# A change to a kernel

A Trainium2 kernel in raw Bass. Each change is traced through the code before it is run; then its result is given, and at the end why.

## The inputs

From the reference program:

~~~python
D_MODEL = 1024
BATCH = 1
SEQ = 1024
DEPTH = 2
DEC_BATCH = 1
DEC_SEQ = 32
PAST_LEN = 512
CHUNK = 64
QBLOCK = 128
HEAD_DIM = 64
ROPE_THETA = 10000.0
EPS = 1e-6
NEG = -1e30
A_HEADS = 4
A_KV_HEADS = 2
A_GROUP = A_HEADS // A_KV_HEADS
WINDOW = 128
B_HEADS = 4
B_SUB = HEAD_DIM // 2
C_HEADS = 4
C_NOPE = 64
C_ROPE = 32
C_QK = C_NOPE + C_ROPE
C_V = 64
C_Q_RANK = 256
C_KV_RANK = 128
M_HEADS = 4
N_MEM = 256
D_FF = 2816
CONV_W = 3
MIX_WIDTH = A_HEADS * HEAD_DIM + B_HEADS * HEAD_DIM + C_HEADS * C_V + M_HEADS * HEAD_DIM
IN_SIZES = (A_HEADS * HEAD_DIM, A_KV_HEADS * HEAD_DIM, A_KV_HEADS * HEAD_DIM,
            2 * B_HEADS * B_SUB, 2 * B_HEADS * B_SUB, B_HEADS * HEAD_DIM,
            C_Q_RANK, C_KV_RANK, C_ROPE, M_HEADS * HEAD_DIM)
IN_COLS = sum(IN_SIZES)
kernel_name = "hybrid_stream_encoder_step"
~~~

The reference program's inputs, by name, type and shape:

~~~text
x_prompt: float32 [1, 1024, 1024]
x_sample: float32 [1, 32, 1024]
cache_a_k: float32 [2, 1, 128, 2, 64]
cache_a_v: float32 [2, 1, 128, 2, 64]
cache_b_k: float32 [2, 1, 512, 8, 32]
cache_b_v: float32 [2, 1, 512, 4, 64]
cache_c_kv: float32 [2, 1, 512, 128]
cache_c_pe: float32 [2, 1, 512, 32]
cache_mem_k: float32 [2, 1, 256, 4, 64]
cache_mem_v: float32 [2, 1, 256, 4, 64]
state_conv: float32 [2, 1, 2, 5632]
mem_prompt: float32 [1, 256, 1024]
norm1_g: float32 [2, 1024]
w_in: float32 [2, 1024, 1952]
a_qn_g: float32 [2, 64]
a_kn_g: float32 [2, 64]
a_sinks: float32 [2, 4]
b_qn_g: float32 [2, 32]
b_kn_g: float32 [2, 32]
b_lambda: float32 [2, 4, 32]
b_subln_g: float32 [2, 64]
c_cq_g: float32 [2, 256]
c_ckv_g: float32 [2, 128]
c_wuq: float32 [2, 256, 384]
c_wukv: float32 [2, 128, 512]
c_qn_g: float32 [2, 96]
c_kn_g: float32 [2, 96]
m_norm_g: float32 [2, 1024]
m_wkv: float32 [2, 1024, 512]
m_qn_g: float32 [2, 64]
m_kn_g: float32 [2, 64]
w_o: float32 [2, 1024, 1024]
norm2_g: float32 [2, 1024]
f_win: float32 [2, 1024, 5632]
f_conv_w: float32 [2, 3, 5632]
f_conv_b: float32 [2, 5632]
f_wout: float32 [2, 2816, 1024]
~~~

## The kernel

This version passes the check below. Parts that the changes do not touch are left out, as marked.

~~~python
import concourse.bass as bass
from concourse import mybir
F32 = mybir.dt.float32
F32R = mybir.dt.float32r
ALU = mybir.AluOpType
ACT = mybir.ActivationFunctionType
AX = mybir.AxisListType
P = 128
DEPTH, D, SEQ, DEC, PAST = 2, 1024, 1024, 32, 512
KC = D // P
T = SEQ + DEC
PT_TILES = SEQ // P
# ... lines 13 to 23 left out
PW = 256
def build_program(nc, I, O, consts):
    nc_alloc = nc.alloc_sbuf_tensor_at
    base0 = 16512
    R_C = base0
    R_H = R_C + 11520
    R_X = R_H + 2 * KC * T * 4
    R_Q = R_X + KC * T * 4
    R_V = R_Q + KC * T * 4
    R_W = R_V + 13 * 256 * 4
    R_END = 229344
    names = [0]
    class Region:
        def __init__(self, start, end):
            self.at, self.end = start, end
        def take(self, name, shape, dtype=F32):
            n = 4
            for s in shape[1:]:
                n *= s
            names[0] += 1
            t = nc_alloc(f"{name}_{names[0]}", list(shape), dtype, offset=self.at)
            self.at += (n + 31) // 32 * 32
            assert self.at <= self.end, (name, self.at - self.end)
            return t
    class Regions:
        def __init__(self, *regions):
            self.regions = regions
        def take(self, name, shape, dtype=F32):
            n = 4
            for s in shape[1:]:
                n *= s
            for r in self.regions:
                if r.at + (n + 31) // 32 * 32 <= r.end:
                    return r.take(name, shape, dtype)
            raise AssertionError(name)
    rc = Region(R_C, R_H)
    ident = rc.take("ident", [P, P])
# ... lines 61 to 63 left out
    cols = rc.take("cols", [P, 3, P])
# ... lines 65 to 75 left out
    h_hi = rh.take("h_hi", [P, KC, T], F32R)
    h_lo = rh.take("h_lo", [P, KC, T], F32R)
    x_t = Region(R_X, R_Q).take("x_t", [P, KC, T])
# ... lines 79 to 95 left out
    R_W2 = R_W + 5120
    kb_s = Region(R_W + 24576, R_END).take("kb_s", [P, 8, PAST + DEC], F32R)
    kc_s = Region(R_W2, R_END).take("kc_s", [P, 8, PAST + DEC], F32R)
    ps = nc.alloc_psum_tensor("ps", [P, 8, 512], F32)
    x_spill = nc.dram_tensor("x_spill", [P, KC * T], F32, kind="Internal").ap()
    o_dram = nc.dram_tensor("o_spill", [KC * P, T], F32, kind="Internal").ap()
    o_tok_dram = nc.dram_tensor("o_tok_spill", [T, 512], F32, kind="Internal").ap()
    all_sems = []
    def sem(name):
        all_sems.append(nc.alloc_semaphore(name))
        return all_sems[-1]
    class S:
        w_loaded0 = sem("w_loaded0")
# ... lines 109 to 111 left out
        small_loaded = sem("small_loaded")
        data_loaded0 = sem("data_loaded0")
        data_loaded1 = sem("data_loaded1")
        out0 = sem("out0")
        out1 = sem("out1")
        out2 = sem("out2")
        out3 = sem("out3")
        hi_done = sem("hi_done")
        lo_done = sem("lo_done")
# ... lines 121 to 127 left out
        loads_done = sem("loads_done")
# ... lines 129 to 150 left out
        norm_hi = sem("norm_hi")
# ... lines 152 to 157 stand in the diff
        cols_turned = sem("cols_turned")
        cols_copied = sem("cols_copied")
# ... lines 160 to 176 left out
        act_hi = sem("act_hi")
        act_lo = sem("act_lo")
# ... lines 179 to 198 left out
    def setup():
# ... lines 200 to 203 left out
        with nc.Block() as block:
# ... lines 205 to 231 left out
            def _(act):
                for n, (k, g) in enumerate(groups):
# ... lines 234 to 236 left out
                    if g == 2:
# ... lines 238 to 240 left out
                        act.activation(sq[:, k % 2, :], x_t[:, k, :], ACT.Square).then_inc(S.sq_done, 1)
# ... lines 242 to 259 left out
    class FirstNorm:
        NROW = (112, 88, 89)
        MEAN_STEP = 32
        def __init__(self, layer):
            w = Region(R_Q + 16 * T, R_V)
# ... lines 265 to 270 stand in the diff
            self.lexp = w.take("lexp", [P, 2])
            self.mem = w.take("mem", [P, 2, D])
            self.mem_sq = w.take("mem_sq", [P, D])
            self.mss = w.take("mss", [P, 2])
            self.mrt = w.take("mrt", [P, 2])
            self.mri = w.take("mri", [P, 2])
            self.e_mem = w.take("e_mem", [P, 2])
            self.roots = w.take("roots", [P, TILES])
            self.mem_t = Region(R_V + 4 * T, R_W).take("mem_t", [P, KC, NMEM])
        def sync(self, sp, weights, gains):
# ... lines 281 to 292 stand in the diff
        def sync_rest(self, sp):
# ... lines 294 to 308 left out
            sp.wait_ge(S.norm_hi, KC)
            sp.wait_ge(S.norm_lo, KC)
        def columns(self, pe, n):
            pe.wait_ge(S.par_loaded, 5 * 16) if n == 0 else pe.wait_ge(S.rest_loaded, 9 * 16)
            if n:
                pe.wait_ge(S.mem_copied, KC - 2 + 2 * (n - 1))
            r = self.NROW[n]
            pe.transpose(ps[:, (2, 2, 3)[n], 0:r], self.rows[0:r, n, :], ident[0:r, 0:r]).then_inc(S.cols_turned, 1)
        def tensor(self, pe):
            for t in range(TILES):
                r = tile_rows(t)
# ... lines 320 to 328 stand in the diff
                pe.wait_ge(S.norm_eps, 2)
# ... lines 330 to 336 left out
        def tensor_rest(self, pe):
            for n in (1, 2):
                self.columns(pe, n)
# ... lines 340 to 361 stand in the diff
                for t in range(2):
# ... lines 363 to 367 left out
            for k in range(4 * n, 4 * n + 4):
                act.wait_ge(S.mem_turned, k // 2 + 1)
                act.mul(self.mem_t[:, k, :], ps[:, 2 + (k // 2) % 2, (k % 2) * NMEM:(k % 2 + 1) * NMEM],
                        cols[:, 0, 104 + k:105 + k]).then_inc(S.mem_copied, 1)
        def scalar_rest(self, act):
            for n in (1, 2):
                act.wait_ge(S.cols_turned, n + 1)
                act.copy(cols[:, n, 0:self.NROW[n]], ps[:, (2, 2, 3)[n], 0:self.NROW[n]]).then_inc(S.cols_copied, 1)
# ... lines 376 to 378 left out
        def vector(self, dve, split_part):
            dve.wait_ge(S.norm_root, 2)
            for r, t0, t1 in ((P, 0, PT_TILES), (DEC, PT_TILES, TILES)):
# ... lines 382 to 388 stand in the diff
                self.low(dve, 2 * kk + 1)
# ... lines 390 to 395 left out
        def vector_rest(self, dve, link):
            dve.wait_ge(S.rest_loaded, 9 * 16)
            dve.wait_ge(S.cols_copied, 3)
# ... lines 399 to 418 left out
    class Piece:
        def __init__(self, p):
            self.product, self.zw, self.w_col, self.over_w = p["product"], p["zw"], p["w_col"], p["over_w"]
            self.copies, self.zsw, self.H, self.hd = p["copies"], p["zsw"], p["H"], p["hd"]
            self.rope_half, self.rope_first, self.rope_extra = p["rope_half"], p["rope_first"], p["rope_extra"]
            self.gain, self.cached, self.raw, self.stack, self.to = p["gain"], p["cached"], p["raw"], p["stack"], p["to"]
            self.res_out, self.v_out, self.placed = p["res_out"], p["v_out"], p["placed"]
            self.steps, self.n_el, self.computed, self.nblk, self.bw = p["steps"], p["n_el"], p["computed"], p["nblk"], p["bw"]
            self.gain_t, self.scale = None, p["scale"]
            self.late_gain, self.shared = p["late_gain"], p["shared"]
            self.eps = p["eps"] if self.w_col is None else e_tok
# ... lines 430 to 438 left out
    class Stage:
        def __init__(self, **parts):
            self.sync, self.tensor, self.scalar = parts["sync"], parts["tensor"], parts["scalar"]
            self.vector, self.gpsimd, self.hooks = parts["vector"], parts["gpsimd"], parts["hooks"]
    def pieces_stage(layer, pieces, start, loads=(), late_loads=(), norm=None, order=None, over_results=None, results_size=0,
                     joint=None, work=None, gains=None):
        w = Region(start, R_END)
        w_hi = w.take("w_hi", [P, KC, PW], F32R)
        w_lo = w.take("w_lo", [P, KC, PW], F32R)
        w_raw = Region(start + KC * PW * 4, R_END).take("w_raw", [P, KC, PW])
        w = work or w
        stage = w.take("stage", [P, 4, 2, PW])
# ... lines 451 to 476 left out
        G = order or [(p, s) for p in pieces for s in range(len(p.steps))]
        NG = len(G)
        at = {(id(p), s): g for g, (p, s) in enumerate(G)}
# ... lines 480 to 517 left out
        w_sem = (S.w_loaded0, S.w_loaded1, S.w_loaded2, S.w_loaded3)
# ... lines 519 to 572 left out
        if True:
# ... lines 574 to 719 left out
                def split(p):
                    n = w_pieces.index(p)
                    for kk in range(4):
                        act.wait_ge(w_sem[kk], 16 * (n + 1))
                        act.copy(w_hi[:, 2 * kk:2 * kk + 2, :], stage[:, kk, :, :]).then_inc(S.hi_done, 1)
# ... lines 725 to 813 left out
                def high(g):
                    p, s = G[g]
                    if not p.splits:
                        return
                    if p.cached is None:
                        act.wait_ge(S.res_done, n_i[g] + 1)
                    elif s == 0 and late_loads:
                        act.wait_ge(S.data_loaded0, 16 * len(late_loads))
                    src, hi, lo = split_views(g)
                    act.copy(hi, src).then_inc(S.act_hi, 1)
# ... lines 824 to 847 left out
            def vector(dve):
# ... lines 849 to 856 left out
                def split(p):
                    n = w_pieces.index(p)
                    for kk in range(4):
                        dve.wait_ge(S.hi_done, 4 * n + kk + 1)
                        dve.tensor_tensor(w_lo[:, 2 * kk:2 * kk + 2, :], stage[:, kk, :, :],
                                          w_hi[:, 2 * kk:2 * kk + 2, :].bitcast(F32), ALU.subtract).then_inc(S.lo_done, 1)
# ... lines 863 to 948 left out
                def low(g):
                    p, s = G[g]
                    if not p.splits:
                        return
                    dve.wait_ge(S.act_hi, f_i[g] + 1)
                    if p.normed:
                        dve.wait_ge(S.res_done, n_i[g] + 1)
                    elif s == 0 and late_loads:
                        dve.wait_ge(S.data_loaded0, 16 * len(late_loads))
                    src, hi, lo = split_views(g)
                    dve.tensor_tensor(lo, src, hi.bitcast(F32), ALU.subtract).then_inc(S.fin_done, 1)
# ... lines 960 to 1025 left out
    def frames(p_out, s_out, layer, pat="h d"):
        def f(t0, nt):
# ... lines 1028 to 1030 left out
            o = s_out[layer, 0]
# ... lines 1032 to 1038 stand in the diff
        nm = w.take("nm", [P, 4, 4])
# ... lines 1040 to 1098 left out
        if True:
            def tensor(pe):
# ... lines 1101 to 1121 left out
                def turn(p):
# ... lines 1123 to 1128 left out
                    sg = segs(j)
# ... lines 1130 to 1138 left out
                def values(p):
# ... lines 1140 to 1144 left out
                    sg = segs(j)
# ... lines 1146 to 1183 left out
            def vector(dve):
# ... lines 1185 to 1248 left out
                for j in range(NJ):
# ... lines 1250 to 1253 left out
                    if p < NPV and pv_jobs[p] == j:
                        p += 1
                        if p >= 4:
# ... lines 1257 to 1262 stand in the diff
                for j in range(NJ):
# ... lines 1264 to 1269 left out
            def scalar(act):
# ... lines 1271 to 1289 left out
                def turned_copy(p):
                    j = pv_jobs[p]
                    r = jobs[j]["rows"]
                    sg = segs(j)
# ... lines 1294 to 1304 left out
                for j in range(NJ + 1):
                    if j + 1 < NJ:
# ... lines 1307 to 1312 stand in the diff
                            take_out(act, p - 2)
# ... lines 1314 to 1317 left out
            def sync(sp):
                if nxt:
                    nxt.hooks["gains"](sp)
# ... lines 1321 to 1326 stand in the diff
                        sp.wait_ge(S.o_copied, 4 * n + 4)
                        sp.dma_start(o_tok_dram[t * P:t * P + r, tok:tok + 256], osb[0:r, n % 4, :]).then_inc(o_sem[n % 4], 16)
                    return
                for p in range(NPV):
                    jb = jobs[pv_jobs[p]]
                    sp.wait_ge(S.o_copied, p + 1)
                    for (row, nrow, col, ncol, src) in jb["out"]:
                        sp.dma_start(o_dram[row:row + nrow, col:col + ncol], src(osb[:, p % 4, :])).then_inc(o_sem[p % 4], 16)
# ... lines 1335 to 1340 stand in the diff
            @block.sync
            def _(sp):
                st.sync(sp)
                if "sync_end" in st.hooks:
                    st.hooks["sync_end"](sp)
            @block.tensor
            def _(pe):
                st.tensor(pe)
            @block.scalar
            def _(act):
                st.scalar(act)
            @block.vector
            def _(dve):
                st.vector(dve)
            @block.gpsimd
            def _(pool):
                st.gpsimd(pool)
        end_of_block()
# ... lines 1359 to 1470 left out
        return pieces_stage(layer, [bq, bk, bv, cached], R_W, order=order + [(bv, 4)], over_results=kb_s, results_size=17408,
                     joint=FOUR_HEADS, gains=Region(R_GAIN, R_END),
                     loads=[(v_big[:, 8:12, :], I["cache_b_v"][layer, 0].rearrange("(t p) h d -> p t (h d)", p=P))],
                     late_loads=[(kc[:, :, :], I["cache_b_k"][layer, 0].rearrange("(t p) h d -> p t (h d)", p=P))])
# ... lines 1475 to 1518 left out
    def pieces_c(layer):
# ... lines 1520 to 1568 left out
        return pieces_stage(layer, pieces, R_W2, order=order, joint=FOUR_HEADS,
            loads=[(w_uq[:, :, :], I["c_wuq"][layer].rearrange("(k p) n -> p k n", p=P))],
# ... lines 1571 to 1588 stand in the diff
        b_rt = w.take("b_rt", [P, TILES, 4])
        b_ri = w.take("b_ri", [P, TILES, 4])
        sq = Region(R_V + 4 * T, R_W).take("x_sq", [P, 2, T])
        w = Region(R_W, R_END)
        stage = w.take("stage", [P, 2, KC, P])
        w_hi = w.take("w_hi", [P, 3, KC, P], F32R)
        w_lo = w.take("w_lo", [P, 3, KC, P], F32R)
        o_tok = w.take("o_tok", [P, TILES, 512])
        order = [0, 1, 6, 7, 4, 5, 2, 3]
        by_feature = [0, 1, 6, 7]
# ... lines 1599 to 1605 stand in the diff
            n = 512 if part < 2 else DEC
            return k, slice(512 * part, 512 * part + n), ps[:, 6 + u % 2, 0:n]
        with nc.Block() as block:
            @block.sync
# ... lines 1610 to 1646 stand in the diff
                    if k < 4:
# ... lines 1648 to 1662 stand in the diff
                    unit_high(u)
# ... lines 1664 to 1666 left out
                for m in range(KC):
                    if m + 3 < KC:
                        split_w(m + 3)
                    act.wait_ge(S.x_added, m + 1)
# ... lines 1671 to 1686 stand in the diff
                    if k < 4:
                        dve.scalar_tensor_tensor(h_lo[:, k, c], src, subln_c[:, 0:1], h_hi[:, k, c].bitcast(F32),
                                                 ALU.mult, ALU.subtract).then_inc(S.tr_low, 1)
                    else:
# ... lines 1691 to 1706 stand in the diff
                for rows, tiles in b_parts:
# ... lines 1708 to 1725 left out
                for m in range(KC):
# ... lines 1727 to 1729 left out
                    xm = x_t[:, m, :].rearrange("p (b c) -> p b c", c=BAND)
                    s0 = 3 * (m % 2)
# ... lines 1732 to 1737 stand in the diff
                def chunk(m, n, k):
                    return dense(pe, w_hi[:, m % 3, k, :], w_lo[:, m % 3, k, :], k, n == 0, n == KC - 1,
                                 h_hi[:, k, :], h_lo[:, k, :], 3 * (m % 2))
                def turn_unit(u):
# ... lines 1742 to 1744 left out
                    else:
                        pe.wait_ge(S.small_loaded, 32)
# ... lines 1747 to 1749 left out
                    for t in (range(4 * part, 4 * part + 4) if part < 2 else [PT_TILES]):
                        r = tile_rows(t)
# ... lines 1752 to 1760 stand in the diff
                    first = chunk(0, n, k)
# ... lines 1762 to 1766 left out
                    if n == 0:
                        pe.wait_ge(S.act_lo, 2)
# ... lines 1769 to 1772 left out
                for m in range(2, KC):
                    pe.wait_ge(S.act_lo, m + 1)
                    pe.wait_ge(S.x_added, m - 1)
                    for n, k in enumerate(order):
                        last = chunk(m, n, k)
                    last.then_inc(S.down_done, 1)
        end_of_block()
    UPC = 2 + SEQ + 2 + DEC
    def ffn_block(layer):
        w = Region(R_Q, R_V)
        act_hi = w.take("act_hi", [P, 2, 2, T], F32R)
        act_lo = w.take("act_lo", [P, 2, 2, T], F32R)
        w = Region(R_W, R_END)
        stage = w.take("stage", [P, 2, 1024])
        w_hi = w.take("w_hi", [P, 3, 1024], F32R)
        w_lo = w.take("w_lo", [P, 3, 1024], F32R)
        up = w.take("up", [P, 2, UPC + 32])
        cv = w.take("cv", [P, 2, UPC - 2])
        up_flat = up[:, :, :].rearrange("p b c -> p (b c)")
        sq = up_flat[:, 0:2 * T].rearrange("p (b c) -> p b c", c=T)
        st_t = w.take("st_t", [2 * FC * 2, 2, P])
        w = Region(R_V + 4 * T, R_W)
        prod = w.take("prod", [P, T])
# ... lines 1796 to 1798 left out
        w_sem = (S.w_loaded0, S.w_loaded1)
        win = I["f_win"][layer].rearrange("(k p) (s m c) -> s m p k c", p=P, s=2, c=P)
        wout = I["f_wout"][layer].rearrange("(m p) n -> m p n", p=P)
        def base(i):
            return 6 * i - 2
        def kind(i):
            return "first" if isinstance(i, int) and i == 0 else "later"
        def units(i):
            if kind(i) == "first":
                return range(4)
            if isinstance(i, int) and i == FG:
                return range(4, 6)
# ... lines 1811 to 1820 stand in the diff
            if p < len(js):
                eng_split(i, js[p])
            elif not (isinstance(i, int) and i == FG):
                nxt = i + 1
                js2 = list(units(nxt))
                q = p - len(js)
                if q < len(js2):
                    eng_split(nxt, js2[q])
        with nc.Block() as block:
            @block.sync
# ... lines 1831 to 1838 stand in the diff
                    else:
                        src = wout[2 * (i - 1) + j - 4]
                        dst = stage[:, sg, :]
                    sp.dma_start(dst, src).then_inc(w_sem[sg], 16)
# ... lines 1843 to 1867 left out
            @block.tensor
# ... lines 1869 to 1875 stand in the diff
                            pe.wait_ge(S.up_copied, 4 * i - 1 + j)
                            if not (isinstance(i, int) and i == 1):
# ... lines 1878 to 1880 left out
                    for k in range(KC):
                        last = dense(pe, w_hi[:, ws, k * P:(k + 1) * P], w_lo[:, ws, k * P:(k + 1) * P], k, k == 0, k == KC - 1,
                                     h_hi[:, k, :], h_lo[:, k, :], 3 * (j % 2))
                    last.then_inc(S.up_done, 1)
                def down(i, par):
# ... lines 1886 to 1892 stand in the diff
                                pe.wait_ge(S.up_copied, 4 * i + 3 + m)
# ... lines 1894 to 1908 left out
                def mean(b):
                    pe.matmul(ps[:, mean_banks[b], 0:BAND], mean_w[:, :], sumsq[:, b * BAND:(b + 1) * BAND],
# ... lines 1911 to 1925 stand in the diff
# ... lines 1926 to 1931 left out
                for half in range(2):
                    if half == 0:
                        pe.wait_ge(S.st_saved, 4 * FG)
                    last = pe.transpose(ps[0:4 * FC, 6 + half, 0:P], conv_st[:, half, :, :].rearrange("p r c -> p (r c)"), ident[:, :])
                last.then_inc(S.tr_done, 1)
            @block.scalar
            def _(act):
# ... lines 1939 to 1945 stand in the diff
                    elif j == 0:
                        if isinstance(i, int) and i == FG:
                            raise AssertionError
                        if isinstance(i, int) and i == 1:
                            act.wait_ge(S.up_done, 2)
                        else:
                            act.wait_ge(S.up_done, 4 * i)
                    elif j in (1, 2):
                        if isinstance(i, int) and i == 1:
                            act.wait_ge(S.up_done, 2 + j)
                        else:
                            act.wait_ge(S.down_done, 8 * (i - 1))
                    elif j == 3:
                        act.wait_ge(S.up_done, 4 * i + 1)
                    elif isinstance(i, int) and i == FG:
                        act.wait_ge(S.up_done, 4 * FG) if j == 4 else act.wait_ge(S.down_done, 8 * (FG - 1))
                    else:
                        act.wait_ge(S.up_done, 4 * i + j - 2)
                    act.copy(w_hi[:, ws, :], stage[:, sg, :]).then_inc(S.hi_done, 1)
                def chunk(i, j):
# ... lines 1966 to 1976 left out
                    act.activation(cv[:, b, :], up[:, b, 2:UPC], ACT.Identity, scale=cols[:, 1, bass.ds(c, 1)],
                                   bias=cols[:, 1, bass.ds(c + 2 * FC, 1)]).then_inc(S.conv_init, 1)
# ... lines 1979 to 1981 left out
                def high(i, par, j):
                    q = j // 2
                    act.wait_ge(S.prod_done, 2 * i + q + 1)
                    if not (isinstance(i, int) and i < 2):
                        act.wait_ge(S.down_done, 8 * (i - 1))
                    act.copy(act_hi[:, par, q, :], prod[:, :]).then_inc(S.act_hi, 1)
# ... lines 1988 to 1997 left out
                def high_x(k):
                    act.mul(h_hi[:, k, :], x_t[:, k, :], cols[:, 0, gain0 + k:gain0 + k + 1]).then_inc(S.norm_hi, 1)
                def root(b):
                    act.wait_ge(S.norm_mean, b + 1)
# ... lines 2002 to 2009 stand in the diff
# ... lines 2010 to 2020 left out
                for m in range(KC):
# ... lines 2022 to 2026 left out
                    act.activation(sq[:, m % 2, :], x_t[:, m, :], ACT.Square).then_inc(S.sq_done, 1)
                act.wait_ge(S.tr_done, 1)
                act.copy(st_t[:, :, :], ps[0:4 * FC, 6:8, 0:P]).then_inc(S.tr_copied, 1)
            @block.vector
# ... lines 2031 to 2037 stand in the diff
# ... lines 2038 to 2056 left out
                def multiply(i, j):
# ... lines 2058 to 2060 left out
                    if not (kind(i) == "first" and q == 0):
                        dve.wait_ge(S.act_lo, 2 * i + q)
                    dve.tensor_tensor(prod[:, 0:SEQ], cv[:, 0, 0:SEQ], cv[:, 1, 0:SEQ], ALU.mult)
                    dve.tensor_tensor(prod[:, SEQ:T], cv[:, 0, SEQ + 2:UPC - 2], cv[:, 1, SEQ + 2:UPC - 2], ALU.mult).then_inc(S.prod_done, 1)
                def low(i, par, j):
                    q = j // 2
                    dve.wait_ge(S.act_hi, 2 * i + q + 1)
                    dve.tensor_tensor(act_lo[:, par, q, :], prod[:, :], act_hi[:, par, q, :].bitcast(F32), ALU.subtract).then_inc(S.act_lo, 1)
                def add(i, m):
# ... lines 2070 to 2072 left out
                    dve.tensor_tensor(xm, ps[:, s0:s0 + 3, 0:BAND], xm, ALU.add).then_inc(S.x_added, 1)
                def body(i, par):
# ... lines 2075 to 2087 left out
                    if kind(i) != "first":
# ... lines 2089 to 2092 left out
                        ahead(i, 5, split)
                def low_x(k):
# ... lines 2095 to 2104 stand in the diff
                dve.wait_ge(S.norm_inv, 1)
# ... lines 2106 to 2119 left out
    def finish():
        w = Region(R_Q, R_END)
        yo = w.take("yo", [P, 2, D])
        with nc.Block() as block:
# ... lines 2124 to 2135 left out
            def _(act):
                for t in range(TILES):
                    r = tile_rows(t)
                    for g in range(2):
                        n = 2 * t + g
                        act.wait_ge(S.tr_done, n + 1)
                        if t >= 2 and g == 0:
                            act.wait_ge((S.out0, S.out1)[t % 2], 16 * (t // 2))
                        act.copy(yo[0:r, t % 2, g * 512:(g + 1) * 512], ps[0:r, n % 4, :]).then_inc(S.tr_copied, 1)
            @block.sync
            def _(sp):
                for t in range(TILES):
# ... lines 2148 to 2150 left out
                    sp.dma_start(dst, yo[0:r, t % 2, :]).then_inc((S.out0, S.out1)[t % 2], 16)
                sp.wait_ge(S.out0, 16 * 5)
                sp.wait_ge(S.out1, 16 * 4)
    setup()
    with nc.Fori(0, DEPTH) as layer:
# ... lines 2156 to 2158 left out
        a = pieces_a(layer)
# ... lines 2160 to 2167 stand in the diff
        "cache_mem_k", "cache_mem_v", "state_conv", "mem_prompt", "norm1_g", "w_in", "a_qn_g", "a_kn_g", "a_sinks",
        "b_qn_g", "b_kn_g", "b_lambda", "b_subln_g", "c_cq_g", "c_ckv_g", "c_wuq", "c_wukv", "c_qn_g", "c_kn_g",
        "m_norm_g", "m_wkv", "m_qn_g", "m_kn_g", "w_o", "norm2_g", "f_win", "f_conv_w", "f_conv_b", "f_wout"]
# ... lines 2171 to 2208 left out
~~~

## The check

Each version is built for the chip and then run in the instruction-level simulator with its race detector on. The run must end, and the outputs must be finite and agree with the reference within bounds. A version can fail by a data race, a semaphore race, a deadlock, NaN or inf, wrong values, a read of memory that it has not written, or a refusal by the build. The simulator fills memory that was never written with NaN and refuses most reads of bytes that still belong to an earlier tile.

## Change 1, to the kernel above

~~~diff
--- before.py
+++ after.py
@@ -152,6 +152,11 @@
         norm_lo = sem("norm_lo")
         norm_step = sem("norm_step")
         par_loaded = sem("par_loaded")
+        gain_loaded = sem("gain_loaded")
+        gain_turned = sem("gain_turned")
+        gain_copied = sem("gain_copied")
+        pre_high = sem("pre_high")
+        pre_low = sem("pre_low")
         rest_loaded = sem("rest_loaded")
         mem_loaded = sem("mem_loaded")
         x_spilled = sem("x_spilled")
@@ -265,6 +270,8 @@
             self.col0 = 2 * 2 * FC
             self.layer = layer
             self.rows = w.take("rows", [P, 3, P])
+            self.gain_rows = w.take("gain_rows", [8, P])
+            self.gain_cols = w.take("gain_cols", [P, 8])
             self.lamv = w.take("lamv", [P, 4, 32])
             self.lprod = w.take("lprod", [P, 2, 32])
             self.lsum = w.take("lsum", [P, 2])
@@ -281,12 +288,13 @@
             layer, rows = self.layer, self.rows
             cw = I["f_conv_w"][layer].rearrange("j (c p) -> j c p", p=P)
             c2 = 2 * FC
+            sp.dma_start(self.gain_rows[:, :], I["norm1_g"][layer].rearrange("(c p) -> c p", p=P)).then_inc(S.gain_loaded, 16)
+            weights(sp)
             sp.dma_start(rows[2 * c2:2 * c2 + 8, 0, :], I["norm1_g"][layer].rearrange("(c p) -> c p", p=P)).then_inc(S.par_loaded, 16)
             sp.dma_start(rows[0:c2, 0, :], cw[0]).then_inc(S.par_loaded, 16)
             sp.dma_start(rows[c2:2 * c2, 0, :], cw[1]).then_inc(S.par_loaded, 16)
             sp.dma_start(rows[2 * c2 + 8:2 * c2 + 16, 0, :], I["norm2_g"][layer].rearrange("(c p) -> c p", p=P)).then_inc(S.par_loaded, 16)
             sp.dma_start(rows[2 * c2 + 16:2 * c2 + 24, 0, :], I["m_norm_g"][layer].rearrange("(c p) -> c p", p=P)).then_inc(S.par_loaded, 16)
-            weights(sp)
             sp.dma_start(self.mem[:, :, :], I["mem_prompt"][0].rearrange("(t p) d -> p t d", p=P)).then_inc(S.mem_loaded, 16)
             gains(sp)
             sp.dma_start(x_spill, x_t[:, :, :].rearrange("p k t -> p (k t)")).then_inc(S.x_spilled, 16)
@@ -320,9 +328,11 @@
                 last = pe.matmul(ps[0:r, 3, self.MEAN_STEP * t:self.MEAN_STEP * (t + 1)], sumsq[:, t * P:t * P + r],
                                  mean_w[:, 0:self.MEAN_STEP], start=True, stop=True)
             last.then_inc(S.norm_mean, 1)
-            self.columns(pe, 0)
+            pe.wait_ge(S.gain_loaded, 16)
+            pe.transpose(ps[:, 7, 0:8], self.gain_rows[:, :], ident[0:8, 0:8]).then_inc(S.gain_turned, 1)
         def tensor_mem(self, pe, n):
             if n == 0:
+                self.columns(pe, 0)
                 pe.wait_ge(S.mem_loaded, 16)
                 pe.wait_ge(S.cols_copied, 1)
                 pe.wait_ge(S.norm_root, 2)
@@ -340,22 +350,25 @@
         def means(self, r, t0, t1):
             return ps[0:r, 3, self.MEAN_STEP * t0:self.MEAN_STEP * t1].rearrange("p (t c) -> p t c", c=self.MEAN_STEP)[:, :, 0]
         def high(self, act, k):
-            act.mul(h_hi[:, k, :], x_t[:, k, :], cols[:, 0, self.col0 + k:self.col0 + k + 1]).then_inc(S.norm_hi, 1)
+            act.mul(h_hi[:, k, :], x_t[:, k, :], self.gain_cols[:, k:k + 1]).then_inc(S.norm_hi, 1)
         def low(self, dve, k):
             dve.wait_ge(S.norm_hi, k + 1)
-            dve.scalar_tensor_tensor(h_lo[:, k, :], x_t[:, k, :], cols[:, 0, self.col0 + k:self.col0 + k + 1],
+            dve.scalar_tensor_tensor(h_lo[:, k, :], x_t[:, k, :], self.gain_cols[:, k:k + 1],
                                      h_hi[:, k, :].bitcast(F32), ALU.mult, ALU.subtract).then_inc(S.norm_lo, 1)
         def scalar(self, act, split_part):
             act.wait_ge(S.norm_mean, 1)
             for r, t0, t1 in ((P, 0, PT_TILES), (DEC, PT_TILES, TILES)):
                 act.activation(self.roots[0:r, t0:t1], self.means(r, t0, t1), ACT.Sqrt, bias=eps_c[0:r, 0:1]).then_inc(S.norm_root, 1)
-            act.wait_ge(S.cols_turned, 1)
-            act.copy(cols[:, 0, 0:self.NROW[0]], ps[:, 2, 0:self.NROW[0]]).then_inc(S.cols_copied, 1)
-            act.wait_ge(S.cols_copied, 1)
+            act.wait_ge(S.gain_turned, 1)
+            act.copy(self.gain_cols[:, :], ps[:, 7, 0:8]).then_inc(S.gain_copied, 1)
+            act.wait_ge(S.gain_copied, 1)
             for kk in range(4):
                 split_part(kk)
                 self.high(act, 2 * kk)
                 self.high(act, 2 * kk + 1)
+            act.wait_ge(S.cols_turned, 1)
+            act.copy(cols[:, 0, 0:self.NROW[0]], ps[:, 2, 0:self.NROW[0]]).then_inc(S.cols_copied, 1)
+            act.wait_ge(S.cols_copied, 1)
         def scalar_mem(self, act, n):
             if n == 0:
                 act.wait_ge(S.mem_loaded, 16)
@@ -382,7 +395,7 @@
                 dve.tensor_scalar(e_tok[0:r, t0:t1], self.means(r, t0, t1), EPS, EPS, ALU.add, ALU.mult).then_inc(S.norm_eps, 1)
             for r, t0, t1 in ((P, 0, PT_TILES), (DEC, PT_TILES, TILES)):
                 dve.reciprocal(r_tok[0:r, t0:t1], self.roots[0:r, t0:t1]).then_inc(S.norm_inv, 1)
-            dve.wait_ge(S.cols_copied, 1)
+            dve.wait_ge(S.gain_copied, 1)
             for kk in range(4):
                 split_part(kk)
                 self.low(dve, 2 * kk)
@@ -1032,7 +1045,7 @@
             return (o.rearrange(f"p {pat} -> p ({pat})") if pat != "c" else o).unsqueeze(1)
         return f
     def attention_stage(jobs, v_of, products, nk, w, prob_at=None, pt_at=None, sinks=False, diff=False, tok=None, tiles=range(TILES),
-                        nxt=None, at=3):
+                        nxt=None, at=3, prepare=None):
         prob = (prob_at or w).take("prob", [P, 4, 1024])
         pt = (pt_at or w).take("pt", [P, 2, 9, P])
         mx = w.take("mx", [P, 4])
@@ -1257,6 +1270,8 @@
                             out_copy(p - 4)
                     if nxt and 0 <= j - at < 4:
                         nxt.hooks["low"](dve, j - at)
+                    if prepare and j >= 12 and (j - 12) % 4 == 0 and (j - 12) // 4 < 4:
+                        prepare.low(dve, (j - 12) // 4)
                 for q in range(max(0, NPV - 3), NPV):
                     out_copy(q)
             def gpsimd(pool):
@@ -1307,6 +1322,8 @@
                         exponent(j + 1)
                     if nxt and 0 <= j - at < 4:
                         nxt.hooks["high"](act, j - at)
+                    if prepare and j >= 12 and (j - 12) % 4 == 0 and (j - 12) // 4 < 4:
+                        prepare.high(act, (j - 12) // 4)
                     if p < NPV and pv_jobs[p] == j - 1:
                         turned_copy(p)
                         if diff and p >= 2:
@@ -1321,6 +1338,8 @@
                     if one_head:
                         sp.wait_ge(S.s_done, 8)
                     nxt.hooks["weights"](sp)
+                if prepare:
+                    prepare.sync(sp)
                 if one_head:
                     for n, t in enumerate(tiles):
                         r = tile_rows(t)
@@ -1335,6 +1354,8 @@
             def sync_end(sp):
                 for q in range(4):
                     sp.wait_ge(o_sem[q], sent[q])
+                if prepare:
+                    prepare.sync_end(sp)
         return Stage(sync=sync, tensor=tensor, scalar=scalar, vector=vector, gpsimd=gpsimd, hooks=dict(sync_end=sync_end))
     def one_stage(st):
         with nc.Block() as block:
@@ -1571,18 +1592,40 @@
             late_loads=[(w_ukv[:, :], I["c_wukv"][layer]),
                         (lat_in[:, :, :], I["cache_c_kv"][layer, 0].rearrange("(t p) c -> p t c", p=P)),
                         (cpe_s[:, :, :], I["cache_c_pe"][layer, 0].rearrange("(t p) c -> p t c", p=P))])
-    def attention_c():
+    class OutPreparation:
+        def __init__(self, layer):
+            self.layer = layer
+            low0 = R_H + 4 * KC * T
+            self.raw = [Region(low0 + 4 * k * T, R_X).take("o_raw", [P, T])[:, :] for k in OUT_BY_FEATURE]
+            self.w_raw = [Region(low0 + 4 * k * T, R_X).take("w_raw", [P, KC, P])[:, :, :] for k in (3, 2)]
+            self.sems = (S.data_loaded0, S.data_loaded1, S.small_loaded, S.loads_done)
+        def sync(self, sp):
+            for i, k in enumerate(OUT_BY_FEATURE):
+                sp.dma_start(self.raw[i], o_dram[k * P:(k + 1) * P, :]).then_inc(self.sems[i], 16)
+            wv = I["w_o"][self.layer].rearrange("(k p) n -> p k n", p=P)
+            for m in range(2):
+                sp.dma_start(self.w_raw[m], wv[:, :, m * P:(m + 1) * P]).then_inc(S.w_loaded0, 16)
+        def sync_end(self, sp):
+            sp.wait_ge(S.w_loaded0, 32)
+        def high(self, act, i):
+            act.wait_ge(self.sems[i], 16)
+            act.copy(h_hi[:, OUT_BY_FEATURE[i], :], self.raw[i]).then_inc(S.pre_high, 1)
+        def low(self, dve, i):
+            dve.wait_ge(S.pre_high, i + 1)
+            dve.tensor_tensor(h_lo[:, OUT_BY_FEATURE[i], :], self.raw[i], h_hi[:, OUT_BY_FEATURE[i], :].bitcast(F32),
+                              ALU.subtract).then_inc(S.pre_low, 1)
+    OUT_BY_FEATURE = [0, 1, 6, 7]
+    def attention_c(prepare):
         return attention_stage(single_jobs(4, lambda h: h, kc_s), lambda kt: v_big[:, kt, :],
                                lambda h: [(2 * h, 2 * h), (2 * h, 2 * h + 1), (2 * h + 1, 2 * h)], 96,
-                               Region(R_W2 + 17408, R_END), tok=256)
+                               Region(R_W2 + 17408, R_END), tok=256, prepare=prepare)
     def dense(pe, wh, wl, kidx, first_k, last_k, rhs_hi, rhs_lo, s0):
         for n, (lh, rh_) in enumerate(((wh, rhs_hi), (wh, rhs_lo), (wl, rhs_hi))):
             for b in range(BANDS):
                 last = pe.matmul(ps[:, s0 + b, 0:BAND], lh, rh_[:, b * BAND:(b + 1) * BAND],
                                  start=(first_k and n == 0), stop=(last_k and n == 2))
         return last
-    def w_o_block(layer):
-        o_in = Region(R_Q, R_V).take("o_in", [P, 4, T])
+    def w_o_block(layer, prepared):
         w = Region(R_Q + 16 * T, R_V)
         b_sq = w.take("b_sq", [P, TILES, 256])
         b_ss = w.take("b_ss", [P, TILES, 4])
@@ -1599,7 +1642,7 @@
         by_token = [4, 5, 2, 3]
         units = [(k, part) for k in by_token for part in range(3)]
         w_sem = (S.w_loaded0, S.w_loaded1)
-        f_sem = (S.data_loaded0, S.data_loaded1, S.out1, S.out2)
+        f_sem = (S.data_loaded0, S.data_loaded1)
         b_parts = [(slice(0, P), slice(0, 4)), (slice(0, P), slice(4, PT_TILES)), (slice(0, DEC), slice(PT_TILES, TILES))]
         def unit_columns(u):
             k, part = units[u]
@@ -1610,37 +1653,36 @@
             def _(sp):
                 wv = I["w_o"][layer].rearrange("(k p) n -> p k n", p=P)
                 def load_w(m):
-                    if m >= 2:
+                    if m >= 4:
                         sp.wait_ge(S.act_lo, m - 1)
                     sp.dma_start(stage[:, m % 2, :, :], wv[:, :, m * P:(m + 1) * P]).then_inc(w_sem[m % 2], 16)
-                def load_feature(i):
-                    k = by_feature[i]
-                    sp.dma_start(o_in[:, i, :], o_dram[k * P:(k + 1) * P, :]).then_inc(f_sem[i], 16)
                 def load_tokens(c, sem):
                     sp.dma_start(o_tok[:, 0:PT_TILES, c:c + 256],
                                  o_tok_dram[0:SEQ, c:c + 256].rearrange("(t p) c -> p t c", p=P)).then_inc(sem, 16)
                     sp.dma_start(o_tok[0:DEC, PT_TILES, c:c + 256], o_tok_dram[SEQ:T, c:c + 256]).then_inc(sem, 16)
-                load_feature(0)
-                load_w(0)
-                load_feature(1)
-                load_w(1)
-                load_feature(2)
+                load_tokens(256, S.small_loaded)
                 load_tokens(0, S.out3)
-                load_feature(3)
-                load_tokens(256, S.small_loaded)
+                load_w(2)
+                load_w(3)
                 sp.dma_start(x_t[:, :, :].rearrange("p k t -> p (k t)"), x_spill).then_inc(S.out0, 16)
-                for m in range(2, KC):
+                for m in range(4, KC):
                     load_w(m)
+                win = I["f_win"][layer].rearrange("(k p) (s m c) -> s m p k c", p=P, s=2, c=P)
+                for j in range(2):
+                    sp.wait_ge(S.act_lo, KC - 1 + j)
+                    sp.dma_start(stage[:, j, :, :], win[j, 0]).then_inc(f_sem[j], 16)
+                for j in range(2):
+                    sp.wait_ge(f_sem[j], 16)
             @block.scalar
             def _(act):
                 def split_w(m):
-                    act.wait_ge(w_sem[m % 2], 16 * (m // 2 + 1))
+                    if m < 2:
+                        act.copy(w_hi[:, m, :, :], prepared.w_raw[m]).then_inc(S.act_hi, 1)
+                        return
+                    act.wait_ge(w_sem[m % 2], 16 * (m // 2))
                     if m >= 3:
                         act.wait_ge(S.down_done, m - 2)
                     act.copy(w_hi[:, m % 3, :, :], stage[:, m % 2, :, :]).then_inc(S.act_hi, 1)
-                def high(i):
-                    act.wait_ge(f_sem[i], 16)
-                    act.copy(h_hi[:, by_feature[i], :], o_in[:, i, :]).then_inc(S.hi_done, 1)
                 def unit_high(u):
                     k, c, src = unit_columns(u)
                     act.wait_ge(S.tr_done, u + 1)
@@ -1648,15 +1690,11 @@
                         act.mul(h_hi[:, k, c], src, subln_c[:, 0:1]).then_inc(S.tr_copied, 1)
                     else:
                         act.copy(h_hi[:, k, c], src).then_inc(S.tr_copied, 1)
-                high(0)
                 split_w(0)
-                high(1)
                 split_w(1)
-                high(2)
                 act.wait_ge(S.out3, 32)
                 for rows, tiles in b_parts:
                     act.activation(b_sq[rows, tiles, :], o_tok[rows, tiles, 0:256], ACT.Square).then_inc(S.sq_done, 1)
-                high(3)
                 act.wait_ge(S.ss_done, 3)
                 act.activation(b_rt[:, :, :], b_ss[:, :, :], ACT.Sqrt, scale=1.0 / HD, bias=eps_c[:, 0:1]).then_inc(S.rt_done, 1)
                 for u in range(6):
@@ -1671,16 +1709,16 @@
                     if m >= 2:
                         act.wait_ge(S.x_sq, m - 1)
                     act.activation(sq[:, m % 2, :], x_t[:, m, :], ACT.Square).then_inc(S.x_ready, 1)
+                    if m == KC - 2:
+                        for j in range(2):
+                            act.wait_ge(f_sem[j], 16)
+                            act.copy(w_hi[:, 2 - 2 * j, :, :], stage[:, j, :, :]).then_inc(S.act_hi, 1)
             @block.vector
             def _(dve):
                 def split_w(m):
                     dve.wait_ge(S.act_hi, m + 1)
-                    dve.tensor_tensor(w_lo[:, m % 3, :, :], stage[:, m % 2, :, :], w_hi[:, m % 3, :, :].bitcast(F32),
+                    dve.tensor_tensor(w_lo[:, m % 3, :, :], prepared.w_raw[m] if m < 2 else stage[:, m % 2, :, :], w_hi[:, m % 3, :, :].bitcast(F32),
                                       ALU.subtract).then_inc(S.act_lo, 1)
-                def low(i):
-                    k = by_feature[i]
-                    dve.wait_ge(S.hi_done, i + 1)
-                    dve.tensor_tensor(h_lo[:, k, :], o_in[:, i, :], h_hi[:, k, :].bitcast(F32), ALU.subtract).then_inc(S.lo_done, 1)
                 def unit_low(u):
                     k, c, src = unit_columns(u)
                     dve.wait_ge(S.tr_copied, u + 1)
@@ -1691,16 +1729,12 @@
                         dve.tensor_tensor(h_lo[:, k, c], src, h_hi[:, k, c].bitcast(F32), ALU.subtract).then_inc(S.tr_low, 1)
                 dve.memset(b_ss[:, PT_TILES, :], 1.0).then_inc(S.dve_step, 1)
                 dve.wait_ge(S.dve_step, 1)
-                low(0)
                 split_w(0)
-                low(1)
                 split_w(1)
-                low(2)
                 for n, (rows, tiles) in enumerate(b_parts):
                     dve.wait_ge(S.sq_done, n + 1)
                     dve.tensor_reduce(b_ss[rows, tiles, :], b_sq[rows, tiles, :].rearrange("p t (h c) -> p t h c", c=HD),
                                       AX.X, ALU.add).then_inc(S.ss_done, 1)
-                low(3)
                 dve.wait_ge(S.rt_done, 1)
                 dve.reciprocal(b_ri[:, :, :], b_rt[:, :, :]).then_inc(S.dve_step, 1)
                 dve.wait_ge(S.dve_step, 2)
@@ -1732,6 +1766,11 @@
                     dve.tensor_tensor(xm, ps[:, s0:s0 + 3, 0:BAND], xm, ALU.add).then_inc(S.x_added, 1)
                     if m:
                         add_sq(m - 1)
+                    if m == KC - 2:
+                        for j in range(2):
+                            dve.wait_ge(S.act_hi, KC + j + 1)
+                            dve.tensor_tensor(w_lo[:, 2 - 2 * j, :, :], stage[:, j, :, :], w_hi[:, 2 - 2 * j, :, :].bitcast(F32),
+                                              ALU.subtract).then_inc(S.act_lo, 1)
                 add_sq(KC - 1)
             @block.tensor
             def _(pe):
@@ -1752,9 +1791,7 @@
                         last = pe.transpose(ps[:, 6 + u % 2, (t % 4) * P:(t % 4) * P + r], o_tok[0:r, t, c:c + P], ident[0:r, 0:r])
                     last.then_inc(S.tr_done, 1)
                 for n, k in enumerate(order):
-                    if k in by_feature:
-                        pe.wait_ge(S.lo_done, n + 1)
-                    else:
+                    if k not in by_feature:
                         pe.wait_ge(S.tr_low, 3 * (n - 3))
                     if n == 0:
                         pe.wait_ge(S.act_lo, 1)
@@ -1811,10 +1848,10 @@
             return range(6)
         def number(i, j):
             if kind(i) == "first":
-                return j, j % 3, j % 2
+                return j, (j + 2) % 3, j % 2
             if isinstance(i, int) and i == FG:
-                return base(i) + j - 4, (1 + j - 4) % 3, j % 2
-            return base(i) + j, (1 + j) % 3, j % 2
+                return base(i) + j - 4, (j - 4) % 3, j % 2
+            return base(i) + j, j % 3, j % 2
         def ahead(i, j, eng_split):
             js = list(units(i))
             p = js.index(j) + 2
@@ -1831,8 +1868,10 @@
             def _(sp):
                 def load(i, j):
                     n, _, sg = number(i, j)
-                    if not (isinstance(n, int) and n < 2):
-                        sp.wait_ge(S.lo_done, n - 1)
+                    if isinstance(n, int) and n < 2:
+                        return
+                    if not (isinstance(n, int) and n < 4):
+                        sp.wait_ge(S.lo_done, n - 3)
                     if j < 4:
                         src = win[j % 2, 2 * i + j // 2]
                         dst = stage[:, sg, :].rearrange("p (k c) -> p k c", c=P)
@@ -1869,7 +1908,7 @@
             def _(pe):
                 def up_unit(i, j):
                     n, ws, _ = number(i, j)
-                    pe.wait_ge(S.lo_done, n + 1)
+                    pe.wait_ge(S.lo_done, n - 1)
                     first = kind(i) == "first"
                     if j < 2:
                         if not first:
@@ -1886,7 +1925,7 @@
                     pe.wait_ge(S.act_lo, 2 * i)
                     for j in (4, 5):
                         n, _, _ = number(i, j)
-                    pe.wait_ge(S.lo_done, n + 1)
+                    pe.wait_ge(S.lo_done, n - 1)
                     for m in range(KC):
                         if m < 2:
                             if not (isinstance(i, int) and i == FG):
@@ -1911,15 +1950,14 @@
                               start=True, stop=True).then_inc(S.norm_mean, 1)
                 mean(0)
                 mean(1)
-                pe.wait_ge(S.lo_done, 2)
                 for k in range(KC):
                     pe.wait_ge(S.norm_lo, k + 1)
                     if k == 2:
                         pe.wait_ge(S.norm_root, 1)
                         mean(2)
                     for j in range(2):
-                        last = dense(pe, w_hi[:, j, k * P:(k + 1) * P], w_lo[:, j, k * P:(k + 1) * P], k, k == 0, k == KC - 1,
-                                     h_hi[:, k, :], h_lo[:, k, :], 3 * j)
+                        last = dense(pe, w_hi[:, number(0, j)[1], k * P:(k + 1) * P], w_lo[:, number(0, j)[1], k * P:(k + 1) * P],
+                                     k, k == 0, k == KC - 1, h_hi[:, k, :], h_lo[:, k, :], 3 * j)
                         if k == KC - 1:
                             last.then_inc(S.up_done, 1)
                 body(0, 0)
@@ -1939,7 +1977,7 @@
                 act.wait_ge(S.pool_step, 1)
                 def split(i, j):
                     n, ws, sg = number(i, j)
-                    act.wait_ge(w_sem[sg], 16 * (n // 2 + 1) if isinstance(n, int) else 8 * (n - (j % 2)) + 16)
+                    act.wait_ge(w_sem[sg], 16 * (n // 2) if isinstance(n, int) else 8 * (n - (j % 2)))
                     if kind(i) == "first":
                         if j == 3:
                             act.wait_ge(S.up_done, 1)
@@ -2002,8 +2040,6 @@
                     act.activation(rinv[:, b * BAND:(b + 1) * BAND], ps[:, mean_banks[b], 0:BAND], ACT.Sqrt,
                                    bias=eps_c[:, 0:1]).then_inc(S.norm_root, 1)
                 high_x(0)
-                split(0, 0)
-                split(0, 1)
                 high_x(1)
                 root(0)
                 root(1)
@@ -2031,7 +2067,7 @@
             def _(dve):
                 def split(i, j):
                     n, ws, sg = number(i, j)
-                    dve.wait_ge(S.hi_done, n + 1)
+                    dve.wait_ge(S.hi_done, n - 1)
                     dve.tensor_tensor(w_lo[:, ws, :], stage[:, sg, :], w_hi[:, ws, :].bitcast(F32), ALU.subtract).then_inc(S.lo_done, 1)
                 def take_up(i, j):
                     b = j % 2
@@ -2095,10 +2131,7 @@
                     dve.wait_ge(S.norm_hi, k + 1)
                     dve.scalar_tensor_tensor(h_lo[:, k, :], x_t[:, k, :], cols[:, 0, gain0 + k:gain0 + k + 1],
                                              h_hi[:, k, :].bitcast(F32), ALU.mult, ALU.subtract).then_inc(S.norm_lo, 1)
-                low_x(0)
-                split(0, 0)
-                split(0, 1)
-                for k in range(1, KC):
+                for k in range(KC):
                     low_x(k)
                 dve.wait_ge(S.norm_root, BANDS)
                 dve.reciprocal(rinv[:, :], rinv[:, :]).then_inc(S.norm_inv, 1)
@@ -2160,8 +2193,9 @@
         joint_stages(attention_b(a), a)
         c = pieces_c(layer)
         joint_stages(attention_a(c), c)
-        one_stage(attention_c())
-        w_o_block(layer)
+        prepare = OutPreparation(layer)
+        one_stage(attention_c(prepare))
+        w_o_block(layer, prepare)
         ffn_block(layer)
     finish()
 _INS = ["x_prompt", "x_sample", "cache_a_k", "cache_a_v", "cache_b_k", "cache_b_v", "cache_c_kv", "cache_c_pe",
~~~

### Trace

1. The diff, hunk by hunk.
- Five new semaphores: `gain_loaded`, `gain_turned`, `gain_copied`, `pre_high`, `pre_low`.
- `FirstNorm`: new `gain_rows` [8, P] and `gain_cols` [P, 8]; the gain load and `weights(sp)` move to the front.
- `tensor`: a transpose into `ps[:, 7, 0:8]`; `columns(pe, 0)` moves to `tensor_mem`.
- `high`/`low` read `gain_cols`; the `cols[:, 0]` copy moves behind the split loop; DVE waits on `gain_copied`.
- `attention_stage` calls `prepare.low/high` at j = 12, 16, 20, 24, plus `sync` and `sync_end`.
- `OutPreparation`: `raw` and `w_raw` are placed over `h_lo`; `o_in` is removed.
- `w_o_block`: loads are reordered, the `load_w` guard becomes `m >= 4`, and two `f_win` units are split into slots 2 and 0.
- `ffn_block`: slots are rotated, waits are lowered by 2, and the first two loads and splits are removed.

2. Gain path. `gain_loaded` ≥ 16 precedes the transpose, `gain_turned` precedes the ACT copy, and both ACT and DVE wait on `gain_copied` before reading `gain_cols`. The operands are legal: an SBUF input, an fp32 PSUM output and an 8×8 identity. Does a later matmul into bank 7 meet the ACT read? Later PE writes into bank 7 stand behind the matmuls that read `h_lo`, which follows `norm_hi`, which follows `gain_copied`. The bank choice and its waits are left out.

3. Moved `columns(pe, 0)`. ACT now waits on `cols_turned` ≥ 1 after its split loop. PE raises it in `tensor_mem(0)` after `par_loaded` ≥ 80, then waits on `cols_copied` ≥ 1. A cycle needs PE, before `tensor_mem(0)`, to wait on ACT work placed after `scalar`. The call sites are left out. Bank 2 is now written later, and some of its other users are left out too. `vector_rest` still waits on `cols_copied` ≥ 3.

4. Placement. `low0 = R_H + 4*KC*T` is the start of `h_lo`, with 4224 B per chunk.
- `raw[i]` is `h_lo` chunk 0, 1, 6 or 7.
- `w_raw[0]` is 4096 B inside chunk 3, and `w_raw[1]` sits inside chunk 2.

`low` runs in place, with the same bytes as input and output, element for element. It waits on `pre_high` ≥ i+1, and `high` waited on that load's own semaphore at 16. ACT's read of `raw[i]` is therefore complete before the overwrite. Whether attention C uses `h_hi` or `h_lo`, and whether NJ exceeds 24, is left out. Four heads over nine tiles would give 36 jobs.

5. Is `w_raw` overwritten before it is read? `unit_low` writes `h_lo[:, 2]` at u = 6..8 and `h_lo[:, 3]` at u = 9..11.
- DVE's `split_w(0)` and `split_w(1)` read these bytes earlier on the same engine.
- Between them DVE waits on `dve_step`, `rt_done` and `tr_copied`.
- ACT's reads are covered by DVE's waits on `act_hi` ≥ 1 and ≥ 2.
- The loads completed at `sync_end` (`w_loaded0` ≥ 32, both DMAs counted).

The values are safe on the chip. The printed wait on `dve_step` ≥ 2 covers DVE's own reads too, since its increment is on the later `reciprocal`.

6. `w_o` stage ring.
- `w_sem[0]` receives m = 2, 4, 6 and is waited at 16, 32, 48, which matches `16*(m//2)`.
- `w_sem[1]` receives m = 3, 5, 7 with the same values.
- `load_w(4)` waits on `act_lo` ≥ 3, the DVE split of m = 2, which itself followed `act_hi` ≥ 3.
- `load_w(7)` waits on 6, the split of m = 5.
- The `win` load j = 0 waits on 7 (m = 6, slot 0), and j = 1 waits on 8 (m = 7, slot 1).

The stage slots close.

7. The new ACT copies at m = 6 write `w_hi[:, 2]` (j = 0) and `w_hi[:, 0]` (j = 1). Slot 2 was last read by chunk 5 and slot 0 by chunk 6. ACT has just waited on `S.x_added` ≥ 7. That follows DVE's add for m = 6, which reads the PSUM that chunk 6 produced, so it must follow `down_done` ≥ 7; that wait line is left out. Chunk 7 reads slot 1 only. DVE at m = 6 has done that add itself, then waits on `act_hi` ≥ 9 and ≥ 10. ACT's count is 8 splits plus 2, so both are reachable.

8. Is there a cycle at m = 6? DVE runs the add for m = 6, then `add_sq(5)`, then waits on `act_hi` ≥ 9.
- ACT at m = 6 needs `x_added` ≥ 7, which is given.
- It needs `x_sq` ≥ 5, from `add_sq(4)`, which is given.
- It needs `f_sem`, whose loads need `act_lo` ≥ 7 and ≥ 8.

ACT splits m = 7 at its iteration 4 (`m + 3`), after `down_done` ≥ 5. DVE's split position is in lines left out. PE needs `act_lo` ≥ 8 before chunk 7, so that split lies at or before iteration 6 or the head of iteration 7. If it lay at the head of 7, DVE would block. The removed-line context gives no sign of this, and the verdict does not rest on it. PE's waits stop at 8 and are `>=`.

9. Removed waits. PE lost its `lo_done` waits in `w_o_block` because `h_hi` and `h_lo` chunks 0, 1, 6 and 7 were finished in the previous block. `x_t` still raises `out0`. `load_tokens` still gives 32 on `small_loaded` and on `out3`. This relies on `end_of_block()` draining and clearing, whose body is left out.

10. FFN hand-over. `w_o_block` takes `stage` (8192 B) and then `w_hi` and `w_lo` (12288 B each) from `R_W`. `ffn_block` takes 8192, 12288 and 12288 from `R_W`. The bytes coincide, and slot 2 lies at the same offset with layout (k c). `win[j, 0]` matches the old source `win[j % 2, 0]`. The FFN tensors carry new names. In raw Bass these are fixed-offset allocations, and `w_raw` in `pieces_stage` already aliases `w_lo`. The Trainium skill does not say how the simulator tracks such aliases, so the ownership check remains an open risk.

11. FFN slots.
- First group: n = 0..3 use slots 2, 0, 1, 2.
- Group i: n = 6i−2+j uses slot j % 3, so n = 4 uses slot 0, which continues (n+2) % 3. For n = 9 the slot is 2.
- Final group: n = 6·FG−2 uses slot 0, which is consistent.

Every slot is shifted by the same rotation, so the reuse distance of 3 and the ACT waits on `up_done` and `down_done` still hold. The n = 2 split writes slot 1, last read by `w_o` chunk 7 in the previous block.

12. FFN counts. Unit n is now increment n−1 of both `hi_done` and `lo_done`.
- DVE and PE wait on n−1.
- Load n needs the split of n−2, count n−3; n = 2 and 3 need none.
- `w_sem`: n = 2 → 16, n = 3 → 16, n = 4 → 32. The symbolic form `8*(n - j%2)` gives 32 for n = 4 and n = 5.
- In the final group j % 2 still equals n % 2.

If `up_unit(0, 0)` were called, its wait value would be −1. The prologue loop handles j = 0 and 1 itself and raises `up_done` twice.

13. Weighing. No printed line gives a certain fault. The counts and rotations agree throughout. The riskiest new accesses are the overwrite of `w_hi[:, 0]` at m = 6, closed by `act.wait_ge(S.x_added, m + 1)`, and the reads through aliased names (steps 4, 5 and 10). A stale-ownership refusal or a race there is possible but not shown. The forecast is a pass.

Verdict before the run: it passes the check (chance of passing: 62 in 100).

### Result

The version read memory that it had not written, or went out of bounds.

~~~text
RuntimeError: Attempt to read data for sbuf tensor w_hi_176_10799 (id: 181) accessed memory that's potentially conflicting with
  - w_hi_170_9877 (line 44, 
~~~

## Trying a fix

Step 10's open ownership risk is the fault: `w_hi_176_10799` (id 181) is the FFN's `w_hi`, and `w_hi_170_9877` is `w_o_block`'s. The list is cut after "line 44". The FFN must read through the writing tensors; `w_lo` has the same slip, so both are handed over.

~~~diff
--- before.py
+++ after.py
@@ -1815,6 +1815,7 @@
                     last.then_inc(S.down_done, 1)
         end_of_block()
+        return w_hi, w_lo
     UPC = 2 + SEQ + 2 + DEC
-    def ffn_block(layer):
+    def ffn_block(layer, split_weights):
         w = Region(R_Q, R_V)
         act_hi = w.take("act_hi", [P, 2, 2, T], F32R)
@@ -1822,6 +1823,6 @@
         w = Region(R_W, R_END)
         stage = w.take("stage", [P, 2, 1024])
-        w_hi = w.take("w_hi", [P, 3, 1024], F32R)
-        w_lo = w.take("w_lo", [P, 3, 1024], F32R)
+        w_hi, w_lo = [t[:, :, :, :].rearrange("p s k c -> p s (k c)") for t in split_weights]
+        w.at += 2 * 3 * 1024 * 4
         up = w.take("up", [P, 2, UPC + 32])
         cv = w.take("cv", [P, 2, UPC - 2])
@@ -2196,6 +2197,6 @@
         prepare = OutPreparation(layer)
         one_stage(attention_c(prepare))
-        w_o_block(layer, prepare)
-        ffn_block(layer)
+        split_weights = w_o_block(layer, prepare)
+        ffn_block(layer, split_weights)
     finish()
 _INS = ["x_prompt", "x_sample", "cache_a_k", "cache_a_v", "cache_b_k", "cache_b_v", "cache_c_kv", "cache_c_pe",
~~~

The FFN now reads slots 2 and 0 through the tensors that `w_o_block` wrote, for both `w_hi` and `w_lo`. The offsets stay, because `w.at` advances by the same 24576 bytes before `up`. The views keep the indexing of the printed lines. New risks are a left-out line that needs a tensor instead of a view, and a later FFN count or race that the refusal hid. The printed counts agree, so a pass is likely. Chance of passing: 82 in 100.

The patched version passed the check.

The run confirms that, with FFN reads of both `w_hi` and `w_lo` through `w_o_block`'s tensors, the check passes; the patched version was not run on a chip. No address, wait or instruction order changes, so the patch only quiets the check. "must read through the writing tensors" is too strong: `w_o_block` could write through tensors made for the FFN. The `w_lo` hand-over was not tested alone.

## Why change 1 failed

The rule comes from the check's statement: the simulator refuses most reads of bytes that still belong to an earlier tile. Before the change `split(0, 0)` and `split(0, 1)` wrote the slots under the FFN's own names before PE read them.

The layout coincides and `end_of_block()` separates write from read, so only the checker objects, provided that call orders the blocks (body left out; chip not run).

The trace in hindsight. Step 10 stood on the fault and let it go. It noted "The FFN tensors carry new names", then leaned on "`w_raw` in `pieces_stage` already aliases `w_lo`". It did not ask who writes slots 2 and 0 under the FFN's `w_hi` before the first read. The change's diff answers: it deletes both pairs of `split(0, 0)` and `split(0, 1)`, and `load` returns for `n < 2`. The cited alias was no precedent, since the printed `split` writes `w_lo` there under its own name.

Step 13's "No printed line gives a certain fault" is therefore false. It also grouped steps 4 and 5 with step 10. There `raw` and `w_raw` are read under the names their DMAs wrote, and the patched version keeps them. Step 8's "If it lay at the head of 7, DVE would block" is also false, though the fault does not turn on it: ACT's copy for j = 0 needs only `act_lo` ≥ 7, so DVE would pass `act_hi` ≥ 9, and its own increment would bring `act_lo` to 8. That would release the j = 1 load into `stage` slot 1 before DVE's split of m = 7 had read it, which gives that split wrong values and is not a deadlock. The counts in steps 6, 11 and 12 hold.

To carry over. When a change moves a fill into an earlier block and the later block allocates its own tensor over the same offsets, find a write under the later tensor's name before its first read. Equal addresses and layout do not satisfy the simulator's ownership check.
